# A change to a kernel

A Trainium2 kernel in raw Bass for eight cores. Each change is traced through the code before it is run; then its result is given, and at the end why.

## The inputs

From the reference program:

~~~python
D_MODEL = 1024
BATCH = 1
SEQ = 1024
DEPTH = 1
N_MIXERS = 2
N_CONV_LAYERS = (DEPTH + N_MIXERS - 1) // N_MIXERS
N_ATTN_LAYERS = DEPTH // N_MIXERS
CONV_KERNEL = 31
CONV_EXPAND = 2
HEAD_DIM = 128
HEADS_PER_GROUP = D_MODEL // HEAD_DIM
DILATED_GROUPS = ((128, 1), (512, 4), (2048, 16))
N_GROUPS = len(DILATED_GROUPS)
N_TOTAL_HEADS = N_GROUPS * HEADS_PER_GROUP
GROUP_WIDTH = HEADS_PER_GROUP * HEAD_DIM
QKV_WIDTH = N_GROUPS * 3 * GROUP_WIDTH
BLOCK = 128
ALIBI_MAX = 8.0
D_FF = 2816
FFN_KERNEL = 3
EPS = 1e-6
kernel_name = "hybrid_conformer_dilated_attn_convffn"
_drawn_inputs = setup_inputs
def setup_inputs(seed: int = 0) -> dict:
    key = jax.random.key(seed)
    ks = jax.random.split(key, 24)
    f32 = jnp.float32
    nrm = lambda k, shape, scale: jax.random.normal(k, shape, f32) * scale
    D, Lc, La = D_MODEL, N_CONV_LAYERS, N_ATTN_LAYERS
    return {
        "x": jax.random.normal(ks[0], (BATCH, SEQ, D), f32),
        "norm_mix": 1.0 + nrm(ks[1], (DEPTH, D), 0.02),
        "norm_ffn": 1.0 + nrm(ks[2], (DEPTH, D), 0.02),
        "cm_w_in": nrm(ks[3], (Lc, D, CONV_EXPAND * D), D ** -0.5),
        "cm_b_in": nrm(ks[4], (Lc, CONV_EXPAND * D), 0.02),
        "cm_dw": nrm(ks[5], (Lc, CONV_KERNEL, D), CONV_KERNEL ** -0.5),
        "cm_dw_b": nrm(ks[6], (Lc, D), 0.02),
        "cm_ln_g": 1.0 + nrm(ks[7], (Lc, D), 0.02),
        "cm_ln_b": nrm(ks[8], (Lc, D), 0.02),
        "cm_w_out": nrm(ks[9], (Lc, D, D), D ** -0.5),
        "cm_b_out": nrm(ks[10], (Lc, D), 0.02),
        "at_w_qkv": nrm(ks[11], (La, D, QKV_WIDTH), D ** -0.5),
        "at_q_norm": 1.0 + nrm(ks[12], (La, N_TOTAL_HEADS, HEAD_DIM), 0.02),
        "at_k_norm": 1.0 + nrm(ks[13], (La, N_TOTAL_HEADS, HEAD_DIM), 0.02),
        "at_w_out": nrm(ks[14], (La, GROUP_WIDTH, D), GROUP_WIDTH ** -0.5),
        "ff_w_up": nrm(ks[15], (DEPTH, D, 2 * D_FF), D ** -0.5),
        "ff_dw": nrm(ks[16], (DEPTH, FFN_KERNEL, 2 * D_FF), FFN_KERNEL ** -0.5),
        "ff_dw_b": nrm(ks[17], (DEPTH, 2 * D_FF), 0.02),
        "ff_w_down": nrm(ks[18], (DEPTH, D_FF, D), D_FF ** -0.5),
    }
def setup_inputs(seed=0):
    import zlib
    import numpy as np
    out = dict(_drawn_inputs(seed))
    spreads = {}
    factors = {'norm_mix': 4.163,
     'norm_ffn': 4.129,
     'cm_b_in': 4.276,
     'cm_ln_g': 4.179,
     'cm_ln_b': 5.058,
     'cm_b_out': 3.004,
     'ff_dw_b': 4.381,
     'cm_dw_b': 5.21}
    for name, (base, spread) in spreads.items():
        noise = np.random.default_rng([zlib.crc32(name.encode()), seed]).standard_normal(out[name].shape)
        drawn = base * np.exp(spread * noise) if base else spread * noise
        out[name] = __import__('jax').numpy.asarray(drawn.astype(out[name].dtype))
    for name, factor in factors.items():
        out[name] = (out[name] * factor).astype(out[name].dtype)
    return out
~~~

## The kernel

This version passes the check below.

~~~python
from contextlib import ExitStack
import concourse.bass as bass
from concourse import mybir
F32 = mybir.dt.float32
F32R = mybir.dt.float32r
ALU = mybir.AluOpType
ACT = mybir.ActivationFunctionType
P = 128
EPS = 1e-6
CORES = 8
PE_TILES = (6, 7)
SHIFTS, GROUP = 4, 32
def column_layout(KT, TAPS, NP, FFK):
    at, n = {}, 0
    for name, size in (("norm_mix", KT), ("norm_ffn", KT), ("b_in", 2 * KT), ("dw_b", KT), ("ln_g", KT), ("ln_b", KT),
                       ("b_out", KT), ("halo_mask", FFK - 1), ("dw", KT * TAPS), ("ff_dw", 2 * NP * FFK),
                       ("ff_dw_b", 2 * NP)):
        at[name] = n
        n += size
    return at, n
def conformer_ffn_core(nc, x, early_in, cols_in, diag_in, gate_in, value_in, w_in, w_out, w_up, w_down, out, TAPS, FFK):
    T, D = out.shape
    KT = D // P
    NP = w_up.shape[0]
    W = x.shape[2] * 2 // KT
    TC = T + FFK - 1
    PAD = TAPS - 1
    HALO = W - T
    assert HALO == PAD + FFK - 1 and T == P and KT == 8 and w_in.shape[0] == KT - 1
    at, NCOLS = column_layout(KT, TAPS, NP, FFK)
    EARLY = at["dw"]
    ROUNDS = -(-TAPS // SHIFTS)
    GROUPS = P // GROUP
    SPAN = TC + SHIFTS * (ROUNDS - 1)
    assert SPAN + SHIFTS - 1 == W + 1
    FIRST_TAPS = (18, 18, 18, 18, 18, 19, TAPS, TAPS)
    DVE_TILES = tuple(c for c in range(KT) if c not in PE_TILES)
    POOL_SUMS = [0]
    for taps in FIRST_TAPS:
        POOL_SUMS.append(POOL_SUMS[-1] + max(TAPS - taps - 1, 0))
    PRODUCTS_BEFORE = (0, 4, 15, 25, 35, 45, 56, 66)
    SQUARES_AFTER = (64, 73)
    SQUARED_LATE = (4, 5, 6, 7)
    COPIES_AFTER = (69, 76)
    GLU_AT = {0: {16: 1}, 1: {9: 2}, 2: {8: 3}, 3: {3: 4, 14: 5}, 4: {8: 6}, 5: {8: 7}}
    JOIN_AT, JOIN_POOL_AT = 1, 5
    RING = 6
    LOAD_COLS, LOADS, KEEP_WARM = 512, 7, 13
    RESIDUALS_FIRST = 4
    SQUARES_FOLDED = {3: (1, 2, 3), 4: (4,), 5: (5,), 6: (6,)}
    SHIFT_TILES, SHIFT_AFTER = (0, 1, 2), 5
    SHIFT_PRODUCT = 52
    SHIFTED_LATE, SHIFT_AT = 4, (4, 11)
    BIG, SMALL, UPS_FIRST = 8, 8, 4
    CH = 1
    LAG = 2
    WD = LAG + 1
    NCH = KT // CH
    SUMMED, SUMS_AFTER = (0, 4, 5), 5
    HALVES = (slice(0, KT // 2), slice(KT // 2, KT))
    B_GATE, B_A, B_STAT, B_PECONV = 0, 2, 7, (0, 2)
    B_SPREAD = 6
    B_IDLE = 5
    B_CONV = (4, 5)
    B_MEAN, B_VAR, B_RMS2 = 6, 7, 4
    B_OUT = (0, 1, 2, 3, 4, 5, 4, 5)
    B_DOWN = 6
    UP_BANKS = 6
    ctx = ExitStack()
    with ctx:
        def sb(name, shape, dt=F32):
            return ctx.enter_context(nc.sbuf_tensor(name, shape, dt))
        def sem(name):
            return ctx.enter_context(nc.semaphore(name))
        xT = sb("xT", [P, KT, W])
        sq = sb("sq", [P, KT, W])
        xg = sb("xg", [P, KT, W])
        first_tile = sb("first_tile", [P, 2, W])
        hT = sb("hT", [P, KT, W])
        uT = sb("uT", [P, KT, W + 1])
        vT = sb("vT", [P, KT, TC])
        zT = sb("zT", [P, KT, TC])
        x2T = sb("x2T", [P, KT, TC])
        std = sb("std", [P, W])
        rstd = sb("rstd", [P, W])
        sig = sb("sig", [P, 2, W])
        prods = sb("prods", [P, RING, TC])
        pool_acc = sb("pool_acc", [P, 2, TC])
        pool_sum = sb("pool_sum", [P, 2, TC])
        shifts = sb("shifts", [P, len(PE_TILES), GROUPS, SPAN])
        neg_shift = sb("neg_shift", [P, TC])
        off_sq = sb("off_sq", [P, TC])
        off_sum = sb("off_sum", [P, 2, TC])
        var = sb("var", [P, TC])
        cols = sb("cols", [P, NCOLS])
        ones = sb("ones", [P, P])
        ident = sb("ident", [P, P])
        spread = sb("spread", [P, LOAD_COLS], F32R)
        eps = sb("eps", [P, 1])
        unread = sb("unread", [P, 4])
        diag = sb("diag", [P, len(PE_TILES), ROUNDS * GROUPS * GROUP])
        counts = diag[:, 0, 0:LOAD_COLS].bitcast(mybir.dt.int32)
        big = sb("big", [P, BIG, 2, KT, P])
        small = sb("small", [P, SMALL, D])
        wd_hi = sb("wd_hi", [P, WD, D], F32R)
        wd_lo = sb("wd_lo", [P, WD, D], F32R)
        y_g = sb("y_g", [P, 2, T])
        y_v = sb("y_v", [P, 2, T])
        silu_g = sb("silu_g", [P, 2, T])
        act = sb("act", [P, 2, T])
        act_hi = sb("act_hi", [P, LAG + 1, T], F32R)
        act_lo = sb("act_lo", [P, LAG + 1, T], F32R)
        out_sb = sb("out_sb", [P, D])
        ps = ctx.enter_context(nc.psum_tensor("ps", [P, 8, 512], F32))
        def col(name, n=0):
            o = at[name] + n
            return cols[:, o:o + 1]
        def tap_col(c, j):
            return col("dw", c * TAPS + j)
        x_loaded = [sem(f"x_loaded{n}") for n in range(2)]
        cols_loaded, taps_loaded, stored = sem("cols_loaded"), sem("taps_loaded"), sem("stored")
        gate0_loaded = [sem(f"gate0_loaded{n}") for n in range(2)]
        gate1_loaded = sem("gate1_loaded")
        big_loaded = [sem(f"big_loaded{n}") for n in range(BIG)]
        small_loaded = [sem(f"small_loaded{n}") for n in range(SMALL)]
        ones_ready, ident_zero, ident_ready = sem("ones_ready"), sem("ident_zero"), sem("ident_ready")
        diag_loaded = [sem(f"diag_loaded{n}") for n in range(len(PE_TILES))]
        counts_ready, spread_ready = sem("counts_ready"), sem("spread_ready")
        x_squared = sem("x_squared")
        x_folded, rms1_summed, std1_ready, rstd1_ready, h1_ready = (
            sem("x_folded"), sem("rms1_summed"), sem("std1_ready"), sem("rstd1_ready"), sem("h1_ready"))
        xg_ready, first_scaled = sem("xg_ready"), sem("first_scaled")
        gate_done, a_done, sig_raw, sig_ready, glu_ready = (
            sem("gate_done"), sem("a_done"), sem("sig_raw"), sem("sig_ready"), sem("glu_ready"))
        dve_tap = [sem("dve_tap_even"), sem("dve_tap_odd")]
        dve_conv, dve_joined, product_ready, pool_tap, pe_conv, pe_conv_out = (
            sem("dve_conv"), sem("dve_joined"), sem("product_ready"), sem("pool_tap"), sem("pe_conv"),
            sem("pe_conv_out"))
        shift_summed, shift_ready, shifted, v_squared, off_ready, squares_ready, edge_ready, spread_out, copied, squares_folded, off_folded, late_squares, late_off = (
            sem("shift_summed"), sem("shift_ready"), sem("shifted"), sem("v_squared"),
            sem("off_ready"), sem("squares_ready"), sem("edge_ready"), sem("spread_out"), sem("copied"),
            sem("squares_folded"), sem("off_folded"), sem("late_squares"), sem("late_off"))
        off_squared, centred, var_ready, std_ready, rstd_ready, scaled, z_ready = (
            sem("off_squared"), sem("centred"), sem("var_ready"), sem("std_ready"),
            sem("rstd_ready"), sem("scaled"), sem("z_ready"))
        out_done, x2_ready, x2_squared, x2_folded, rms2_summed, std2_ready, rstd2_raw, rstd2_ready, h2_ready = (
            sem("out_done"), sem("x2_ready"), sem("x2_squared"), sem("x2_folded"), sem("rms2_summed"),
            sem("std2_ready"), sem("rstd2_raw"), sem("rstd2_ready"), sem("h2_ready"))
        x2g_ready, first_up_ready = sem("x2g_ready"), sem("first_up_ready")
        up_g, up_v, g_first, v_first, g_second, v_second, g_taps, v_taps = (
            sem("up_g"), sem("up_v"), sem("g_first"), sem("v_first"), sem("g_second"), sem("v_second"),
            sem("g_taps"), sem("v_taps"))
        silu_ready, act_ready, act_hi_ready, act_lo_ready, wd_hi_ready, wd_lo_ready, down_done = (
            sem("silu_ready"), sem("act_ready"), sem("act_hi_ready"), sem("act_lo_ready"), sem("wd_hi_ready"),
            sem("wd_lo_ready"), sem("down_done"))
        summed = [sem(f"summed{n}") for n in range(2)]
        out_ready = [sem(f"out_ready{n}") for n in range(2)]
        def conv_slot(n, e):
            return ps[:, B_CONV[n % 2], e * 256:e * 256 + TC]
        shifted_ready = {c: (pe_conv_out, n + 1) for n, c in enumerate(PE_TILES)}
        for n, c in enumerate(DVE_TILES):
            shifted_ready[c] = (shifted, 1) if c < SHIFTED_LATE else (dve_conv, n + 1)
        squared = {c: 1 for c in range(SHIFTED_LATE)}
        for n, c in enumerate(SQUARED_LATE):
            squared[c] = n + 2
        def up_tile(p, half):
            return first_tile[:, half, 0:TC] if p == 0 else ps[:, (2 * p + half) % UP_BANKS, 0:TC]
        block = ctx.enter_context(nc.Block())
        @block.sync
        def _(sp):
            def load_big(n, src):
                sp.dma_start(big[:, n % BIG].rearrange("p g k c -> p (g k c)"), src).then_inc(big_loaded[n % BIG], 16)
            def load_small(n, src):
                sp.dma_start(small[:, n % SMALL], src).then_inc(small_loaded[n % SMALL], 16)
            sp.dma_start(xT[:, HALVES[0], :].rearrange("p k w -> p (k w)"), x[0]).then_inc(x_loaded[0], 16)
            sp.dma_start(big[:, 0, 0, HALVES[0]].rearrange("p k c -> p (k c)"), gate_in[0]).then_inc(gate0_loaded[0], 16)
            sp.dma_start(xT[:, HALVES[1], :].rearrange("p k w -> p (k w)"), x[1]).then_inc(x_loaded[1], 16)
            sp.dma_start(big[:, 0, 0, HALVES[1]].rearrange("p k c -> p (k c)"), gate_in[1]).then_inc(gate0_loaded[1], 16)
            sp.dma_start(big[:, 0, 1].rearrange("p k c -> p (k c)"), value_in).then_inc(big_loaded[0], 16)
            sp.dma_start(big[:, 1, 0].rearrange("p k c -> p (k c)"), w_in[0][:, 0:D]).then_inc(gate1_loaded, 16)
            sp.dma_start(cols[:, EARLY:], cols_in).then_inc(taps_loaded, 16)
            sp.dma_start(big[:, 1, 1].rearrange("p k c -> p (k c)"), w_in[0][:, D:]).then_inc(big_loaded[1], 16)
            for c in range(2, KT):
                load_big(c, w_in[c - 1])
            sp.wait_ge(spread_ready, 1)
            for n in range(len(PE_TILES)):
                sp.dma_start(diag[:, n], diag_in[n]).then_inc(diag_loaded[n], 16)
            for m in range(KT):
                load_small(m, w_out[m])
            sp.wait_ge(pe_conv, len(PE_TILES))
            for p in range(BIG):
                sp.wait_ge(a_done, p + 1)
                load_big(KT + p, w_up[p])
                if p >= UPS_FIRST:
                    sp.wait_ge(out_done, p - UPS_FIRST + 1)
                    load_small(KT + p - UPS_FIRST, w_down[p - UPS_FIRST])
            for p in range(BIG - UPS_FIRST, SMALL):
                sp.wait_ge(out_done, p + 1)
                load_small(KT + p, w_down[p])
            for p in range(NP - SMALL):
                if p + BIG < NP:
                    sp.wait_ge(up_v, p + 1)
                    load_big(KT + BIG + p, w_up[p + BIG])
                sp.wait_ge(wd_lo_ready, p + 1)
                load_small(KT + SMALL + p, w_down[p + SMALL])
            sp.wait_ge(out_ready[0], 1)
            sp.dma_start(out[:, 0:D // 2], out_sb[:, 0:D // 2]).then_inc(stored, 16)
            sp.wait_ge(stored, 2 * 16)
        @block.gpsimd
        def _(pool):
            g = nc.gpsimd
            g.iota(counts, pattern=[[7919, LOAD_COLS]], base=-4194304, channel_multiplier=40503).then_inc(counts_ready, 1)
            g.memset(ones[:, :], 1.0 / D).then_inc(ones_ready, 1)
            g.memset(eps[:, :], EPS).then_inc(ones_ready, 1)
            g.memset(ident[:, :], 0.0).then_inc(ident_zero, 1)
            for c in PE_TILES:
                g.memset(uT[:, c, W:], 0.0).then_inc(edge_ready, 1)
            pool.wait_ge(ident_zero, 1)
            g.affine_select(out=ident[:, :], in_=ident[:, :], compare_op=ALU.not_equal, fill=1.0, base=0,
                            pattern=[[-1, P]], channel_multiplier=1).then_inc(ident_ready, 1)
            number = 0
            for c in range(KT):
                count = TAPS - FIRST_TAPS[c]
                for i in range(2, count + 1):
                    pool.wait_ge(product_ready, number + min(i + 1, count))
                    summed_so_far = POOL_SUMS[c] + (i - 2 if i == count else max(i - 3, 0))
                    if summed_so_far:
                        pool.wait_ge(pool_tap, summed_so_far)
                    acc = pool_acc[:, i % 2, :]
                    if i < count:
                        before = prods[:, (number + i - 2) % RING, :] if i < 4 else acc
                        ins = g.tensor_tensor(acc, before, prods[:, (number + i) % RING, :], ALU.add)
                    else:
                        n = DVE_TILES.index(c)
                        if n >= 2:
                            pool.wait_ge(dve_conv, n - 1)
                        dst = pool_sum[:, n % 2, :]
                        ins = g.tensor_tensor(dst, pool_acc[:, 0, :], pool_acc[:, 1, :], ALU.add)
                    ins.then_inc(pool_tap, 1)
                number += count
            pool.wait_ge(v_squared, 1)
            g.tensor_tensor(sq[:, 0:2, 0:TC], sq[:, 0:2, 0:TC], sq[:, 2:4, 0:TC], ALU.add).then_inc(squares_folded, 1)
            pool.wait_ge(squares_folded, 1)
            g.tensor_tensor(sq[:, 0, 0:TC], sq[:, 0, 0:TC], sq[:, 1, 0:TC], ALU.add).then_inc(squares_folded, 1)
            pool.wait_ge(shifted, 1)
            pool.wait_ge(*shifted_ready[4])
            g.tensor_tensor(off_sum[:, 0, :], vT[:, 3, :], vT[:, 4, :], ALU.add).then_inc(off_folded, 1)
            pool.wait_ge(h2_ready, KT)
            for p in range(NP):
                pool.wait_ge(wd_hi_ready, p + 1)
                g.tensor_tensor(wd_lo[:, p % WD, :], small[:, p % SMALL, :], wd_hi[:, p % WD, :].bitcast(F32),
                                ALU.subtract).then_inc(wd_lo_ready, 1)
        @block.scalar
        def _(a):
            s = nc.scalar
            a.dma_start(cols[:, 0:EARLY], early_in).then_inc(cols_loaded, 16)
            a.wait_ge(ones_ready, 2)
            def load_table(func, n):
                s.activation(unread[:, n:n + 1], eps[:, :], func)
            load_table(ACT.Sqrt, 0)
            a.wait_ge(x_loaded[0], 16)
            a.wait_ge(cols_loaded, 16)
            for k in range(KT):
                if k == KT // 2:
                    a.wait_ge(x_loaded[1], 16)
                s.activation(xg[:, k, :], xT[:, k, :], ACT.Copy, scale=col("norm_mix", k)).then_inc(xg_ready, 1)
            a.wait_ge(rms1_summed, 1)
            s.activation(std[:, :], ps[:, B_STAT, 0:W], ACT.Sqrt, bias=eps[:, :]).then_inc(std1_ready, 1)
            load_table(ACT.Sigmoid, 1)
            def sigmoid(c):
                if c == 0:
                    a.wait_ge(first_scaled, 1)
                    gate = first_tile[:, 0, :]
                else:
                    a.wait_ge(gate_done, c + 1)
                    gate = ps[:, B_GATE + c % 2, 0:W]
                if c >= 2:
                    a.wait_ge(glu_ready, c - 1)
                s.activation(sig[:, c % 2, :], gate, ACT.Sigmoid,
                             bias=col("b_in", KT + c)).then_inc(sig_raw, 1)
                a.wait_ge(sig_raw, c + 1)
                s.activation(sig[:, c % 2, 0:HALO], sig[:, c % 2, 0:HALO], ACT.Copy,
                             scale=col("halo_mask")).then_inc(sig_ready, 1)
            products = [(c, i) for c in range(KT) for i in range(TAPS - FIRST_TAPS[c])]
            def product(number):
                c, i = products[number]
                j = FIRST_TAPS[c] + i
                if i == 0:
                    a.wait_ge(glu_ready, c + 1)
                if number >= RING:
                    m, k = products[number - RING]
                    a.wait_ge(pool_tap, POOL_SUMS[m] + (k - 1 if k >= 2 else k + 1))
                s.activation(prods[:, number % RING, :], uT[:, c, j:j + TC], ACT.Copy,
                             scale=tap_col(c, j)).then_inc(product_ready, 1)
            def shift():
                a.wait_ge(shift_summed, 1)
                s.activation(neg_shift[:, :], ps[:, B_MEAN, 0:TC], ACT.Copy,
                             scale=-KT / len(SHIFT_TILES)).then_inc(shift_ready, 1)
            def square(first, end):
                a.wait_ge(*shifted_ready[end - 1])
                s.activation(sq[:, first:end, 0:TC], vT[:, first:end, :], ACT.Square).then_inc(v_squared, 1)
            def copy_shifts(n):
                a.wait_ge(spread_out, n + 1)
                s.activation(shifts[:, n].rearrange("p (b g) t -> p b (g t)", b=2), ps[:, B_SPREAD:B_SPREAD + 2, 0:GROUPS // 2 * SPAN],
                             ACT.Copy).then_inc(copied, 1)
            a.wait_ge(taps_loaded, 16)
            ends = PRODUCTS_BEFORE[1:] + (len(products),)
            for c in range(KT):
                sigmoid(c)
                for number in range(PRODUCTS_BEFORE[c], ends[c]):
                    product(number)
                    if number == SHIFT_PRODUCT:
                        shift()
                    if number == SQUARES_AFTER[0]:
                        square(0, SHIFTED_LATE)
                    if number == SQUARES_AFTER[1]:
                        square(SQUARED_LATE[0], SQUARED_LATE[0] + 1)
                    if number in COPIES_AFTER:
                        copy_shifts(COPIES_AFTER.index(number))
            load_table(ACT.Sqrt, 2)
            for c in SQUARED_LATE[1:]:
                square(c, c + 1)
            a.wait_ge(off_ready, 1)
            s.activation(off_sq[:, :], ps[:, B_MEAN, 0:TC], ACT.Square).then_inc(off_squared, 1)
            a.wait_ge(var_ready, 1)
            s.activation(std[:, 0:TC], var[:, :], ACT.Sqrt, bias=eps[:, :]).then_inc(std_ready, 1)
            for k in range(KT):
                a.wait_ge(scaled, k // CH + 1)
                s.activation(zT[:, k, :], vT[:, k, :], ACT.Silu, scale=col("ln_g", k),
                             bias=col("ln_b", k)).then_inc(z_ready, 1)
            load_table(ACT.Sqrt, 3)
            for m in range(KT):
                a.wait_ge(x2_ready, m + 1)
                s.activation(sq[:, m, 0:TC], x2T[:, m, :], ACT.Square).then_inc(x2_squared, 1)
                s.activation(xg[:, m, 0:TC], x2T[:, m, :], ACT.Copy, scale=col("norm_ffn", m)).then_inc(x2g_ready, 1)
            a.wait_ge(rms2_summed, 1)
            s.activation(std[:, 0:TC], ps[:, B_RMS2, 0:TC], ACT.Sqrt, bias=eps[:, :]).then_inc(std2_ready, 1)
            def split_down(p):
                a.wait_ge(small_loaded[p % SMALL], 16 * (p // SMALL + 2))
                if p >= WD:
                    a.wait_ge(down_done, p - WD + 1)
                s.activation(wd_hi[:, p % WD, :], small[:, p % SMALL, :], ACT.Copy).then_inc(wd_hi_ready, 1)
            for p in range(NP):
                split_down(p)
                for half, y, done, first in ((0, y_g, up_g, g_first), (1, y_v, up_v, v_first)):
                    f = p + half * NP
                    if p == 0:
                        a.wait_ge(first_up_ready, half + 1)
                    else:
                        a.wait_ge(done, p + 1)
                    if p >= 2:
                        a.wait_ge(act_ready, p - 1)
                    s.activation(y[:, p % 2, :], up_tile(p, half)[:, FFK - 1:], ACT.Identity,
                                 scale=col("ff_dw", (FFK - 1) * 2 * NP + f), bias=col("ff_dw_b", f)).then_inc(first, 1)
                a.wait_ge(g_taps, p + 1)
                s.activation(silu_g[:, p % 2, :], y_g[:, p % 2, :], ACT.Silu).then_inc(silu_ready, 1)
                a.wait_ge(act_ready, p + 1)
                if p > LAG:
                    a.wait_ge(down_done, p - LAG)
                s.activation(act_hi[:, p % (LAG + 1), :], act[:, p % 2, :], ACT.Copy).then_inc(act_hi_ready, 1)
            a.wait_ge(summed[1], 1)
            s.activation(out_sb[:, D // 2:], ps[:, B_DOWN + 1, :], ACT.Copy).then_inc(out_ready[1], 1)
            a.wait_ge(out_ready[1], 1)
            a.dma_start(out[:, D // 2:], out_sb[:, D // 2:]).then_inc(stored, 16)
        @block.vector
        def _(dve):
            v = nc.vector
            dve.wait_ge(counts_ready, 1)
            v.tensor_scalar(spread[:, :], counts, 0.6180339, None, ALU.mult).then_inc(spread_ready, 1)
            def square(tiles):
                v.tensor_tensor(sq[:, tiles, :], xT[:, tiles, :], xT[:, tiles, :], ALU.mult).then_inc(x_squared, 1)
            def fold(first, tiles):
                v.tensor_tensor(sq[:, first:first + tiles, :], sq[:, first:first + tiles, :],
                                sq[:, first + tiles:first + 2 * tiles, :], ALU.add).then_inc(x_folded, 1)
            dve.wait_ge(x_loaded[0], 16)
            square(HALVES[0])
            dve.wait_ge(x_squared, 1)
            fold(0, 2)
            dve.wait_ge(x_folded, 1)
            fold(0, 1)
            dve.wait_ge(x_loaded[1], 16)
            square(HALVES[1])
            dve.wait_ge(x_squared, 2)
            fold(KT // 2, 2)
            def scale_first(half, bank, done):
                dve.wait_ge(done, 1)
                v.tensor_tensor(first_tile[:, half, :], ps[:, bank, 0:W], rstd[:, :],
                                ALU.mult).then_inc(first_scaled, 1)
            def scale_x(tiles):
                v.tensor_tensor(hT[:, tiles, :], xg[:, tiles, :], rstd[:, :].unsqueeze(1).broadcast_to([P, KT // 2, W]),
                                ALU.mult).then_inc(h1_ready, 1)
            def glu(c):
                dve.wait_ge(sig_ready, c + 1)
                if c == 0:
                    dve.wait_ge(first_scaled, 2)
                    value = first_tile[:, 1, :]
                else:
                    dve.wait_ge(a_done, c + 1)
                    value = ps[:, B_A + c % 2, 0:W]
                v.scalar_tensor_tensor(out=uT[:, c, 0:W], in0=value, scalar=col("b_in", c),
                                       in1=sig[:, c % 2, :], op0=ALU.add, op1=ALU.mult).then_inc(glu_ready, 1)
            next_glu = [0]
            def glu_up_to(c):
                while next_glu[0] <= c:
                    glu(next_glu[0])
                    next_glu[0] += 1
            dve.wait_ge(std1_ready, 1)
            v.reciprocal(rstd[:, :], std[:, :]).then_inc(rstd1_ready, 1)
            dve.wait_ge(rstd1_ready, 1)
            dve.wait_ge(cols_loaded, 16)
            dve.wait_ge(xg_ready, KT // 2)
            scale_x(HALVES[0])
            scale_first(0, B_GATE, gate_done)
            dve.wait_ge(xg_ready, KT)
            scale_x(HALVES[1])
            scale_first(1, B_A, a_done)
            glu_up_to(0)
            def join(n, ends):
                c = DVE_TILES[n]
                for e in range(2):
                    dve.wait_ge(dve_tap[e], ends[e])
                other = conv_slot(n, FIRST_TAPS[c] % 2)
                v.tensor_tensor(vT[:, c, :], vT[:, c, :], other, ALU.add).then_inc(dve_joined, 1)
            def join_pool(n):
                c = DVE_TILES[n]
                dve.wait_ge(dve_joined, n + 1)
                dve.wait_ge(pool_tap, POOL_SUMS[c + 1])
                v.tensor_tensor(vT[:, c, :], vT[:, c, :], pool_sum[:, n % 2, :], ALU.add).then_inc(dve_conv, 1)
            dve.wait_ge(taps_loaded, 16)
            taps_done = [0, 0]
            for n, c in enumerate(DVE_TILES):
                glu_up_to(c)
                dve.wait_ge(glu_ready, c + 1)
                ends = tuple(taps_done)
                taps = FIRST_TAPS[c]
                for j in range(taps):
                    e = j % 2
                    if j >= 2:
                        dve.wait_ge(dve_tap[e], taps_done[e])
                    elif n >= 2:
                        dve.wait_ge(dve_joined, n - 1)
                    acc, src, w = conv_slot(n, e), uT[:, c, j:j + TC], tap_col(c, j)
                    if j == 0:
                        ins = v.tensor_scalar(acc, src, w, col("dw_b", c), ALU.mult, ALU.add)
                    elif j == 1 and c >= SHIFTED_LATE:
                        dve.wait_ge(shift_ready, 1)
                        ins = v.scalar_tensor_tensor(out=acc, in0=src, scalar=w, in1=neg_shift[:, :], op0=ALU.mult,
                                                     op1=ALU.add)
                    elif j == 1:
                        ins = v.tensor_scalar(acc, src, w, None, ALU.mult)
                    else:
                        dst = vT[:, c, :] if j == taps - 1 else acc
                        ins = v.scalar_tensor_tensor(out=dst, in0=src, scalar=w, in1=acc, op0=ALU.mult, op1=ALU.add)
                    ins.then_inc(dve_tap[e], 1)
                    taps_done[e] += 1
                    if n and j == JOIN_AT:
                        join(n - 1, ends)
                    if n and j == JOIN_POOL_AT:
                        join_pool(n - 1)
                    if (c, j) == SHIFT_AT:
                        dve.wait_ge(shift_ready, 1)
                        dve.wait_ge(dve_conv, n)
                        v_n = vT[:, 0:SHIFTED_LATE, :]
                        v.tensor_tensor(v_n, v_n, neg_shift[:, :].unsqueeze(1).broadcast_to([P, SHIFTED_LATE, TC]),
                                        ALU.add).then_inc(shifted, 1)
                    if j in GLU_AT.get(c, {}):
                        glu_up_to(GLU_AT[c][j])
            join(n, taps_done)
            join_pool(n)
            assert next_glu[0] == KT
            def pe_out(n):
                c = PE_TILES[n]
                dve.wait_ge(pe_conv, n + 1)
                v.scalar_tensor_tensor(out=vT[:, c, :], in0=ps[:, B_PECONV[n], 0:TC], scalar=col("dw_b", c),
                                       in1=neg_shift[:, :], op0=ALU.add, op1=ALU.add).then_inc(pe_conv_out, 1)
            pe_out(0)
            dve.wait_ge(dve_conv, len(DVE_TILES))
            dve.wait_ge(pe_conv_out, 1)
            v.tensor_tensor(off_sum[:, 1, :], vT[:, 5, :], vT[:, 6, :], ALU.add).then_inc(late_off, 1)
            for n, c in enumerate((5, 6)):
                dve.wait_ge(v_squared, squared[c])
                if n:
                    dve.wait_ge(late_squares, n)
                v.tensor_tensor(sq[:, 4, 0:TC], sq[:, 4, 0:TC], sq[:, c, 0:TC], ALU.add).then_inc(late_squares, 1)
            pe_out(1)
            def over_tiles(ap, width=TC):
                return ap.unsqueeze(1).broadcast_to([P, CH, width])
            dve.wait_ge(squares_ready, 1)
            dve.wait_ge(off_squared, 1)
            v.tensor_tensor(var[:, :], ps[:, B_VAR, 0:TC], off_sq[:, :], ALU.subtract).then_inc(var_ready, 1)
            for n in range(NCH):
                v_n = vT[:, n * CH:(n + 1) * CH, :]
                v.tensor_tensor(v_n, v_n, over_tiles(ps[:, B_MEAN, 0:TC]), ALU.subtract).then_inc(centred, 1)
                if n == 0:
                    dve.wait_ge(std_ready, 1)
                    v.reciprocal(rstd[:, 0:TC], std[:, 0:TC]).then_inc(rstd_ready, 1)
                    dve.wait_ge(rstd_ready, 1)
                dve.wait_ge(centred, n + 1)
                v.tensor_tensor(v_n, v_n, over_tiles(rstd[:, 0:TC]), ALU.mult).then_inc(scaled, 1)
            for m in range(KT):
                dve.wait_ge(out_done, m + 1)
                v.scalar_tensor_tensor(out=x2T[:, m, :], in0=ps[:, B_OUT[m], 0:TC], scalar=col("b_out", m),
                                       in1=xT[:, m, PAD:], op0=ALU.add, op1=ALU.add).then_inc(x2_ready, 1)
                for k in SQUARES_FOLDED.get(m, ()):
                    dve.wait_ge(x2_squared, k + 1)
                    if k > 1:
                        dve.wait_ge(x2_folded, k - 1)
                    v.tensor_tensor(sq[:, 0, 0:TC], sq[:, 0, 0:TC], sq[:, k, 0:TC], ALU.add).then_inc(x2_folded, 1)
            dve.wait_ge(std2_ready, 1)
            dve.wait_ge(scaled, NCH)
            v.reciprocal(rstd[:, 0:TC], std[:, 0:TC]).then_inc(rstd2_raw, 1)
            o = at["halo_mask"]
            dve.wait_ge(rstd2_raw, 1)
            v.tensor_tensor(rstd[:, 0:FFK - 1], rstd[:, 0:FFK - 1], cols[:, o:o + FFK - 1], ALU.mult).then_inc(rstd2_ready, 1)
            dve.wait_ge(rstd2_ready, 1)
            dve.wait_ge(x2_ready, KT)
            for k in range(KT):
                v.scalar_tensor_tensor(out=hT[:, k, 0:TC], in0=x2T[:, k, :], scalar=col("norm_ffn", k),
                                       in1=rstd[:, 0:TC], op0=ALU.mult, op1=ALU.mult).then_inc(h2_ready, 1)
            for half, done in ((0, up_g), (1, up_v)):
                dve.wait_ge(done, 1)
                v.tensor_tensor(up_tile(0, half), ps[:, half, 0:TC], rstd[:, 0:TC], ALU.mult).then_inc(first_up_ready, 1)
            for p in range(NP):
                for half, y, first, second, taps in ((0, y_g, g_first, g_second, g_taps),
                                                     (1, y_v, v_first, v_second, v_taps)):
                    f, up = p + half * NP, up_tile(p, half)
                    y_p = y[:, p % 2, :]
                    dve.wait_ge(first, p + 1)
                    v.scalar_tensor_tensor(out=y_p, in0=up[:, 1:1 + T], scalar=col("ff_dw", 2 * NP + f), in1=y_p,
                                           op0=ALU.mult, op1=ALU.add).then_inc(second, 1)
                    dve.wait_ge(second, p + 1)
                    v.scalar_tensor_tensor(out=y_p, in0=up[:, 0:T], scalar=col("ff_dw", f), in1=y_p,
                                           op0=ALU.mult, op1=ALU.add).then_inc(taps, 1)
                dve.wait_ge(silu_ready, p + 1)
                dve.wait_ge(v_taps, p + 1)
                if p >= 2:
                    dve.wait_ge(act_lo_ready, p - 1)
                v.tensor_tensor(act[:, p % 2, :], silu_g[:, p % 2, :], y_v[:, p % 2, :], ALU.mult).then_inc(act_ready, 1)
                dve.wait_ge(act_hi_ready, p + 1)
                v.tensor_tensor(act_lo[:, p % (LAG + 1), :], act[:, p % 2, :], act_hi[:, p % (LAG + 1), :].bitcast(F32),
                                ALU.subtract).then_inc(act_lo_ready, 1)
            dve.wait_ge(summed[0], 1)
            v.tensor_copy(out_sb[:, 0:D // 2], ps[:, B_DOWN, :]).then_inc(out_ready[0], 1)
        @block.tensor
        def _(pe):
            mm = nc.tensor.matmul
            def keep_busy(times):
                for n in range(times):
                    mm(ps[:, B_IDLE, 0:LOAD_COLS], spread[:, 0:P], spread[:, :], start=True, stop=True)
            pe.wait_ge(spread_ready, 1)
            keep_busy(LOADS)
            def rms1():
                pe.wait_ge(ones_ready, 2)
                for n, k in enumerate(SUMMED):
                    pe.wait_ge(x_folded, 3 if n else 2)
                    ins = mm(ps[:, B_STAT, 0:W], ones[:, :], sq[:, k, :], start=(n == 0), stop=(n == len(SUMMED) - 1))
                ins.then_inc(rms1_summed, 1)
            def spread_shifts(n):
                c = PE_TILES[n]
                if n == 0:
                    pe.wait_ge(ident_ready, 1)
                    pe.wait_ge(edge_ready, len(PE_TILES))
                else:
                    pe.wait_ge(copied, n)
                pe.wait_ge(glu_ready, c + 1)
                for g in range(GROUPS):
                    for s in range(SHIFTS):
                        to = slice(s * GROUP, (s + 1) * GROUP)
                        b, first = B_SPREAD + g // 2, g % 2 * SPAN
                        ins = mm(ps[to, b, first:first + SPAN], ident[:, g * GROUP:(g + 1) * GROUP], uT[:, c, s:s + SPAN],
                                 start=True, stop=True, skip_group_check=True)
                ins.then_inc(spread_out, 1)
            def convolve(n, rounds):
                bank = B_PECONV[n]
                if rounds[0] == 0:
                    pe.wait_ge(diag_loaded[n], 16)
                    pe.wait_ge(copied, n + 1)
                for q in rounds:
                    for g in range(GROUPS):
                        to, m = slice(g * GROUP, (g + 1) * GROUP), (q * GROUPS + g) * GROUP
                        ins = mm(ps[to, bank, 0:TC], diag[:, n, m:m + GROUP],
                                 shifts[:, n, g, q * SHIFTS:q * SHIFTS + TC], start=(q == 0), stop=(q == ROUNDS - 1),
                                 skip_group_check=True)
                if rounds[-1] == ROUNDS - 1:
                    ins.then_inc(pe_conv, 1)
            for c in range(KT):
                for half, bank, signal in ((0, B_GATE, gate_done), (1, B_A, a_done)):
                    if c == KT - 1 and half:
                        spread_shifts(0)
                    if c == 1 and half == 0:
                        pe.wait_ge(gate1_loaded, 16)
                    elif c or half:
                        pe.wait_ge(big_loaded[c], 16)
                    if c >= 2:
                        pe.wait_ge(glu_ready, c - 1)
                    for k in range(KT):
                        if c == half == 0:
                            pe.wait_ge(gate0_loaded[k * 2 // KT], 16)
                            pe.wait_ge(xg_ready, k + 1)
                        if c == 1 and half == 0:
                            pe.wait_ge(h1_ready, k * 2 // KT + 1)
                        ins = mm(ps[:, bank + c % 2, 0:W], big[:, c % BIG, half, k, :], (hT if c else xg)[:, k, :],
                                 start=(k == 0), stop=(k == KT - 1))
                        if c == half == 0 and k == SUMS_AFTER:
                            rms1()
                    ins.then_inc(signal, 1)
                if c == SHIFT_AFTER:
                    pe.wait_ge(dve_conv, len(SHIFT_TILES))
                    for k in SHIFT_TILES:
                        ins = mm(ps[:, B_MEAN, 0:TC], ones[:, :], vT[:, k, :], start=(k == SHIFT_TILES[0]),
                                 stop=(k == SHIFT_TILES[-1]))
                    ins.then_inc(shift_summed, 1)
            def stats():
                pe.wait_ge(off_folded, 1)
                mm(ps[:, B_MEAN, 0:TC], ones[:, :], off_sum[:, 0, :], start=True, stop=False)
                pe.wait_ge(late_off, 1)
                mm(ps[:, B_MEAN, 0:TC], ones[:, :], off_sum[:, 1, :], start=False, stop=False)
                pe.wait_ge(squares_folded, 2)
                mm(ps[:, B_VAR, 0:TC], ones[:, :], sq[:, 0, 0:TC], start=True, stop=False)
                pe.wait_ge(late_squares, 2)
                mm(ps[:, B_VAR, 0:TC], ones[:, :], sq[:, 4, 0:TC], start=False, stop=False)
                pe.wait_ge(*shifted_ready[KT - 1])
                mm(ps[:, B_MEAN, 0:TC], ones[:, :], vT[:, KT - 1, :], start=False, stop=True).then_inc(off_ready, 1)
                pe.wait_ge(v_squared, squared[KT - 1])
                mm(ps[:, B_VAR, 0:TC], ones[:, :], sq[:, KT - 1, 0:TC], start=False, stop=True).then_inc(squares_ready, 1)
            convolve(0, range(ROUNDS // 2))
            spread_shifts(1)
            convolve(0, range(ROUNDS // 2, ROUNDS))
            convolve(1, range(ROUNDS))
            stats()
            keep_busy(KEEP_WARM)
            def out_tile(m, k):
                ins = mm(ps[:, B_OUT[m], 0:TC], small[:, m, k * P:(k + 1) * P], zT[:, k, :],
                         start=(k == 0), stop=(k == KT - 1))
                if k == KT - 1:
                    ins.then_inc(out_done, 1)
            for m in range(KT // 2):
                pe.wait_ge(small_loaded[m], 16)
            for k in range(KT):
                pe.wait_ge(z_ready, k + 1)
                for m in range(KT // 2):
                    out_tile(m, k)
            for m in range(KT // 2, KT):
                pe.wait_ge(small_loaded[m], 16)
                if m >= 6:
                    pe.wait_ge(x2_ready, m - 1)
                for k in range(KT):
                    out_tile(m, k)
            def residual(tiles):
                for k in tiles:
                    pe.wait_ge(x2_ready, k + 1)
                    n = k * P % 512
                    mm(ps[:, B_DOWN + k * P // 512, n:n + P], x2T[:, k, FFK - 1:], ident[:, :], start=(n == 0), stop=False,
                       is_transpose=True, skip_group_check=True)
            pe.wait_ge(x2_folded, KT - 2)
            mm(ps[:, B_RMS2, 0:TC], ones[:, :], sq[:, 0, 0:TC], start=True, stop=False)
            pe.wait_ge(ident_ready, 1)
            residual(range(RESIDUALS_FIRST))
            pe.wait_ge(x2_squared, KT)
            mm(ps[:, B_RMS2, 0:TC], ones[:, :], sq[:, KT - 1, 0:TC], start=False, stop=True).then_inc(rms2_summed, 1)
            residual(range(RESIDUALS_FIRST, KT))
            def up(p):
                pe.wait_ge(big_loaded[p % BIG], 16 * (p // BIG + 2))
                for half, signal, free in ((0, up_g, g_taps), (1, up_v, v_taps)):
                    if p >= UP_BANKS // 2:
                        pe.wait_ge(free, p - UP_BANKS // 2 + 1)
                    for k in range(KT):
                        h2 = hT[:, k, 0:TC]
                        if p == 0:
                            pe.wait_ge(x2g_ready, k + 1)
                            h2 = xg[:, k, 0:TC]
                        elif p == 1 and half == 0:
                            pe.wait_ge(h2_ready, k + 1)
                        ins = mm(ps[:, (2 * p + half) % UP_BANKS, 0:TC], big[:, p % BIG, half, k, :], h2,
                                 start=(k == 0), stop=(k == KT - 1))
                    ins.then_inc(signal, 1)
            def down(p, banks=(0, 1)):
                pe.wait_ge(wd_lo_ready, p + 1)
                pe.wait_ge(act_hi_ready, p + 1)
                for n in banks:
                    c = slice(n * 512, (n + 1) * 512)
                    for i, (lhs, rhs) in enumerate(((act_hi, wd_hi), (act_hi, wd_lo), (act_lo, wd_hi))):
                        if i == 2:
                            pe.wait_ge(act_lo_ready, p + 1)
                        ins = mm(ps[:, B_DOWN + n, :], lhs[:, p % (LAG + 1), :], rhs[:, p % WD, c], start=False,
                                 stop=(p == NP - 1 and i == 2), skip_group_check=True)
                    if p == NP - 1:
                        ins.then_inc(summed[n], 1)
                return ins
            for p in range(NP):
                up(p)
                if p >= LAG:
                    down(p - LAG).then_inc(down_done, 1)
            for p in range(NP - LAG, NP):
                down(p)
def kernel(x, norm_mix, norm_ffn, cm_w_in, cm_b_in, cm_dw, cm_dw_b, cm_ln_g, cm_ln_b, cm_w_out, cm_b_out,
           at_w_qkv, at_q_norm, at_k_norm, at_w_out, ff_w_up, ff_dw, ff_dw_b, ff_w_down):
    import numpy as np
    import concourse.bacc as bacc
    from concourse.bass_utils import run_bass_kernel_spmd
    seq, d = x.shape[1:]
    taps, ffk, ff = cm_dw.shape[1], ff_dw.shape[1], ff_w_down.shape[1]
    kt, npair, t = d // P, ff // P, seq // CORES
    halo = taps - 1 + ffk - 1
    w = t + halo
    def columns(vec):
        return np.asarray(vec).reshape(-1, P).T
    w_in = np.asarray(cm_w_in)[0].reshape(kt, P, 2, kt, P)[:, :, ::-1].transpose(3, 1, 2, 0, 4).reshape(kt, P, -1)
    w_out = np.asarray(cm_w_out)[0].reshape(kt, P, kt, P).transpose(2, 1, 0, 3).reshape(kt, P, -1)
    w_up = np.asarray(ff_w_up)[0].reshape(kt, P, 2, npair, P).transpose(3, 1, 2, 0, 4).reshape(npair, P, -1)
    w_down = np.asarray(ff_w_down)[0].reshape(npair, P, d)
    gate, value = w_in[0][:, :d].reshape(P, 2, d // 2).transpose(1, 0, 2), w_in[0][:, d:]
    dw = np.asarray(cm_dw)[0].reshape(taps, kt, P).transpose(2, 1, 0)
    rounds = -(-taps // SHIFTS)
    diag = np.zeros((len(PE_TILES), SHIFTS, GROUP, rounds, P // GROUP, GROUP), np.float32)
    row = np.arange(GROUP)
    for n, c in enumerate(PE_TILES):
        for j in range(taps):
            diag[n, j % SHIFTS, row, j // SHIFTS, :, row] = dw[:, c, j].reshape(-1, GROUP).T
    shared = {k: np.ascontiguousarray(v) for k, v in
              (("diag", diag.reshape(len(PE_TILES), P, -1)), ("gate", gate), ("value", value), ("w_in", w_in[1:]), ("w_out", w_out), ("w_up", w_up), ("w_down", w_down))}
    x_padded = np.concatenate([np.zeros((halo, d), np.float32), np.asarray(x)[0]], axis=0)
    in_maps = []
    for core in range(CORES):
        mask = np.full((P, ffk - 1), 0.0 if core == 0 else 1.0, np.float32)
        table = np.concatenate(
            [columns(norm_mix), columns(norm_ffn), columns(cm_b_in), columns(cm_dw_b), columns(cm_ln_g),
             columns(cm_ln_b), columns(cm_b_out), mask, dw.reshape(P, -1), columns(ff_dw), columns(ff_dw_b)], axis=1)
        early = column_layout(kt, taps, npair, ffk)[0]["dw"]
        x_core = x_padded[core * t:core * t + w].reshape(w, 2, kt // 2, P).transpose(1, 3, 2, 0).reshape(2, P, -1)
        arrays = {"x": np.ascontiguousarray(x_core), "early": np.ascontiguousarray(table[:, :early]),
                  "cols": np.ascontiguousarray(table[:, early:]), **shared}
        in_maps.append({f"in_{k}": v for k, v in arrays.items()})
    nc = bacc.Bacc("TRN2", target_bir_lowering=False)
    aps = {k: nc.dram_tensor(f"in_{k}", v.shape, F32, kind="ExternalInput").ap() for k, v in arrays.items()}
    out = nc.dram_tensor("out", (t, d), F32, kind="ExternalOutput").ap()
    conformer_ffn_core(nc, aps["x"], aps["early"], aps["cols"], aps["diag"], aps["gate"], aps["value"], aps["w_in"],
                       aps["w_out"], aps["w_up"], aps["w_down"], out, taps, ffk)
    r = run_bass_kernel_spmd(nc, in_maps, core_ids=list(range(CORES)))
    return np.concatenate([r.results[core]["out"] for core in range(CORES)], axis=0).reshape(x.shape)
~~~

## The check

Each version is built for the chip and then run in the instruction-level simulator with its race detector on. The run must end, and the outputs must be finite and agree with the reference within bounds. A version can fail by a data race, a semaphore race, a deadlock, NaN or inf, wrong values, a read of memory that it has not written, or a refusal by the build. The simulator fills memory that was never written with NaN and refuses most reads of bytes that still belong to an earlier tile.

## Change 1, to the kernel above

~~~diff
--- before.py
+++ after.py
@@ -59,7 +59,7 @@
     SUMMED, SUMS_AFTER = (0, 4, 5), 5
     HALVES = (slice(0, KT // 2), slice(KT // 2, KT))
     B_GATE, B_A, B_STAT, B_PECONV = 0, 2, 7, (0, 2)
-    B_SPREAD = 6
+    B_SPREAD = ((6, 7, 0, 2), (6, 7, 1, 3))
     B_IDLE = 5
     B_CONV = (4, 5)
     B_MEAN, B_VAR, B_RMS2 = 6, 7, 4
@@ -301,8 +301,10 @@
                 s.activation(sq[:, first:end, 0:TC], vT[:, first:end, :], ACT.Square).then_inc(v_squared, 1)
             def copy_shifts(n):
                 a.wait_ge(spread_out, n + 1)
-                s.activation(shifts[:, n].rearrange("p (b g) t -> p b (g t)", b=2), ps[:, B_SPREAD:B_SPREAD + 2, 0:GROUPS // 2 * SPAN],
-                             ACT.Copy).then_inc(copied, 1)
+                for first in (0, 2):
+                    b, end = B_SPREAD[n][first], B_SPREAD[n][first + 1]
+                    s.activation(shifts[:, n, first:first + 2, :], ps[:, b:end + 1:end - b, 0:SPAN],
+                                 ACT.Copy).then_inc(copied, 1)
             a.wait_ge(taps_loaded, 16)
             ends = PRODUCTS_BEFORE[1:] + (len(products),)
             for c in range(KT):
@@ -561,20 +563,20 @@
                     pe.wait_ge(ident_ready, 1)
                     pe.wait_ge(edge_ready, len(PE_TILES))
                 else:
-                    pe.wait_ge(copied, n)
+                    pe.wait_ge(copied, 2 * n)
                 pe.wait_ge(glu_ready, c + 1)
-                for g in range(GROUPS):
-                    for s in range(SHIFTS):
-                        to = slice(s * GROUP, (s + 1) * GROUP)
-                        b, first = B_SPREAD + g // 2, g % 2 * SPAN
-                        ins = mm(ps[to, b, first:first + SPAN], ident[:, g * GROUP:(g + 1) * GROUP], uT[:, c, s:s + SPAN],
+                for d in range(SHIFTS):
+                    for g in range(GROUPS):
+                        s = (g + d) % SHIFTS
+                        rows, to = slice(g * GROUP, (g + 1) * GROUP), slice(s * GROUP, (s + 1) * GROUP)
+                        ins = mm(ps[to, B_SPREAD[n][g], 0:SPAN], ident[rows, rows], uT[rows, c, s:s + SPAN],
                                  start=True, stop=True, skip_group_check=True)
                 ins.then_inc(spread_out, 1)
             def convolve(n, rounds):
                 bank = B_PECONV[n]
                 if rounds[0] == 0:
                     pe.wait_ge(diag_loaded[n], 16)
-                    pe.wait_ge(copied, n + 1)
+                    pe.wait_ge(copied, 2 * (n + 1))
                 for q in rounds:
                     for g in range(GROUPS):
                         to, m = slice(g * GROUP, (g + 1) * GROUP), (q * GROUPS + g) * GROUP
~~~

### Trace

1. The diff by hunk:
   - `B_SPREAD` changes from base bank 6 to one bank per group: n=0 has (6, 7, 0, 2), n=1 has (6, 7, 1, 3).
   - `copy_shifts(n)` goes from one ScalarE copy to two, each from a stepped pair of PSUM banks into `shifts[:, n, first:first + 2, :]`. Each adds 1 to `copied`.
   - `spread_shifts` waits on `copied` 2n instead of n. Its 16 matmuls now have K=32 (`ident[rows, rows]`, `uT[rows, c, ...]`), a new order, and columns 0:SPAN of bank `B_SPREAD[n][g]`.
   - `convolve` waits on `copied` 2(n+1) instead of n+1.

2. Sizes. TAPS=31, FFK=3, T=128, so TC=130, HALO=32, W=160, ROUNDS=8, SPAN=130+28=158. A row of 158 fp32 is 632 bytes, inside a 2 KiB bank. `uT` is W+1=161 wide, and the furthest read, s=3, ends at 161. In bounds.

3. Does each K=32 product give the old values? Old: `ident[:, g*32:(g+1)*32]` selected rows g*32+m of `uT` over K=128. New: `ident[rows, rows]` is the diagonal 32x32 block, so out[m, t] = uT[g*32+m, c, s+t], placed at partition s*32+m. The terms dropped were zeros times other rows. For g=0..3 at a given d, s=(g+d)%4: d=0 gives (0,0),(1,1),(2,2),(3,3); d=1 gives (0,1),(1,2),(2,3),(3,0); d=3 ends at g=3, s=2. All 16 pairs appear once, so all 128 partitions of each bank are written. Same values.

4. Is the operand form legal? `lhsT` and `rhs` start at the same partition 0/32/64/96, and the output starts at 0/32/64/96. The Trainium skill's TensorE page takes the row tile from the operands' start and the column tile from the output's start at exactly those four values, and reports a 4x4 arrangement with K=M=32. `ident` is fully written by `affine_select`, and the wait `pe.wait_ge(ident_ready, 1)` stands at n=0. The `uT` tail column comes from the memsets covered by `edge_ready` 2, and columns 0:W from `glu_ready` c+1. Closed.

5. Can different row tiles meet in one bank? The Trainium skill's PSUM page warns that writes from different row tiles to one bank and quadrant collide. Here row tile g writes only `B_SPREAD[n][g]`, and the four entries of each tuple are distinct. Within a bank only row tile g writes, to four different quadrants. Each `start=True` clears bits only of the written quadrant, and nothing accumulates. Between n=0 and n=1, banks 6 and 7 keep the same row tiles, and `copied` 2 lies between. No collision.

6. Are banks 0 and 2 free for `spread_shifts(0)`? It is issued at c=7 after the gate matmuls (bank 0+1=1) and before the value matmuls (bank 2+1=3). Banks 0 and 2 hold the gate and value of c=6. The PE has `pe.wait_ge(glu_ready, c + 1)` with c=6, so 7. `glu(6)` reads bank 2 and follows `sig_ready` 7, which follows the sigmoid's read of bank 0. Both readers are finished. Bank 1, possibly still unread, is not in the tuple; bank 3 is written afterwards. Closed.

7. Banks 6 and 7 at that point: bank 6 was last read by `shift()` after product 52. `sigmoid(6)` is on the same ScalarE queue after product 55, and `glu(6)` needs it. ScalarE is strict FIFO by the skill, and its chained `sig_raw` completes behind that read. Bank 7 was `B_STAT`, read before `std1_ready`. Closed.

8. Banks 1 and 3 for `spread_shifts(1)`: `glu_ready` 8 for c=7 covers the sigmoid's read of bank 1 and glu's read of bank 3. It is issued midway through `convolve(0)`, whose partial sum sits open in bank 0 after rounds 0..3. Does any new `start=True` clear that group's bits? The targets are 6, 7, 1, 3; bank 0 is absent. Had the n=0 tuple been reused, the sum would have been lost; it is not.

9. Does `convolve` overwrite an uncopied spread? `convolve(0)` writes bank 0, which held group 2 of n=0, after `copied` 2. Increment 1 is the copy of banks 6, 7 and increment 2 the copy of banks 0, 2, so both are done. `convolve(1)` writes bank 2 after `copied` 4. `stats()` writes 6 and 7 after that too. `pe_out(0)` on VectorE reads bank 0 once `pe_conv` is 1; the concurrent ScalarE copy for n=1 reads 6, 7, 1, 3. Disjoint.

10. Semaphore counts. Total on `copied` is 4. Increments 3 and 4 follow `spread_out` 2, which follows the PE's wait for 2; so a wait for 2 cannot be met by later increments. The increments come from one in-order engine. No other line waits on `copied`. `spread_out` still rises once per n, on the last matmul (d=3, g=3). With row tiles concurrent, could that fire before an earlier one ends? The TensorE page states MATMULs start and complete in program order and that one increment on the last tile is sound. Closed.

11. The stepped slices: first=0 gives 6:8:1, banks 6 and 7. First=2 gives 0:3:2 for n=0, banks 0 and 2, and 1:4:2 for n=1, banks 1 and 3. Each input is [128, 2, 158], as is `shifts[:, n, first:first + 2, :]`. Element step is 512 or 1024, within 16 bits. Partition stays in dim 0. ScalarE may read PSUM this way, staying on the same partition across banks. If a detector took the span between banks, the inside bank is 1 for n=0 (gate 7, written earlier on PE and read earlier on ScalarE) and 2 for n=1 (written next only after `copied` 4). Whether the builder accepts a slice step is not shown in the kernel, though access patterns are step and count pairs.

12. Deadlock? `copy_shifts(0)` sits after product 69, once `sigmoid(7)` is issued; that needs only the gate of 7, earlier than the spread on PE. `spread_shifts(0)` needs `glu(6)`, reached on VectorE at tile 4, tap 8. `glu(7)` at tile 5, tap 8 needs the value of 7, behind the spread only. `copy_shifts(1)` after product 76 needs `spread_out` 2, hence `copied` 2 and glu 8. The product ring needs pool progress, which does not wait on `copied`. No cycle.

13. Later use of the newly touched banks: `out_tile` writes 0 to 3 after `z_ready`, downstream of both copies on ScalarE and of `pe_out`. Closed.

14. Weighing: no fault met. The riskiest new access is the spread for n=1 into banks 1 and 3 beside the open sum in bank 0; `pe.wait_ge(glu_ready, c + 1)` and the separate tuple close it. Residual risk is builder handling of the stepped slice and the inferred row tile. The forecast is a pass.

Verdict before the run: it passes the check (chance of passing: 88 in 100).

### Result

The version passed the check.

## Why change 1 passed

A near version failed with a data race:

~~~text
PsumBankConflict: PSUM bank conflict (core 0): PE WRITE(ps) and the earlier PE WRITE(ps) both use PSUM bank 6, partitions 32-63, and nothing orders them: the earlier instruction is PE instruction #135 and engine PE is only synchronized with PE instructions through #125. PSUM collision: two Tensor Engine matmuls from different row tiles (stationary operands at SBUF partitions 32 and 0, tiling mode 32x32) write the same PSUM bank quadrant (partitions 32-63 and 32-63) without ordering. The PE array runs different row tiles of one tiling mode concurrently; on trn2 this is NRT error 1004 (PSUM_COLLISION) at 4 or more fp32 columns per matmul and silently wrong sums at 1-2 columns.
[cut]
~~~

From that version to this one:

~~~diff
--- before.py
+++ after.py
@@ -60,5 +60,5 @@
     HALVES = (slice(0, KT // 2), slice(KT // 2, KT))
     B_GATE, B_A, B_STAT, B_PECONV = 0, 2, 7, (0, 2)
-    B_SPREAD = 6
+    B_SPREAD = ((6, 7, 0, 2), (6, 7, 1, 3))
     B_IDLE = 5
     B_CONV = (4, 5)
@@ -302,6 +302,8 @@
             def copy_shifts(n):
                 a.wait_ge(spread_out, n + 1)
-                s.activation(shifts[:, n].rearrange("p (b g) t -> p b (g t)", b=2), ps[:, B_SPREAD:B_SPREAD + 2, 0:GROUPS // 2 * SPAN],
-                             ACT.Copy).then_inc(copied, 1)
+                for first in (0, 2):
+                    b, end = B_SPREAD[n][first], B_SPREAD[n][first + 1]
+                    s.activation(shifts[:, n, first:first + 2, :], ps[:, b:end + 1:end - b, 0:SPAN],
+                                 ACT.Copy).then_inc(copied, 1)
             a.wait_ge(taps_loaded, 16)
             ends = PRODUCTS_BEFORE[1:] + (len(products),)
@@ -562,5 +564,5 @@
                     pe.wait_ge(edge_ready, len(PE_TILES))
                 else:
-                    pe.wait_ge(copied, n)
+                    pe.wait_ge(copied, 2 * n)
                 pe.wait_ge(glu_ready, c + 1)
                 for d in range(SHIFTS):
@@ -568,6 +570,5 @@
                         s = (g + d) % SHIFTS
                         rows, to = slice(g * GROUP, (g + 1) * GROUP), slice(s * GROUP, (s + 1) * GROUP)
-                        b, first = B_SPREAD + g // 2, g % 2 * SPAN
-                        ins = mm(ps[to, b, first:first + SPAN], ident[rows, rows], uT[rows, c, s:s + SPAN],
+                        ins = mm(ps[to, B_SPREAD[n][g], 0:SPAN], ident[rows, rows], uT[rows, c, s:s + SPAN],
                                  start=True, stop=True, skip_group_check=True)
                 ins.then_inc(spread_out, 1)
@@ -576,5 +577,5 @@
                 if rounds[0] == 0:
                     pe.wait_ge(diag_loaded[n], 16)
-                    pe.wait_ge(copied, n + 1)
+                    pe.wait_ge(copied, 2 * (n + 1))
                 for q in rounds:
                     for g in range(GROUPS):
~~~

The place most easily broken is `spread_shifts`. Its matmuls now take 32 rows, `ident[rows, rows]`, so group g is row tile g, and four row tiles are at work in one loop. The rule that decides the case is on the Trainium skill's PSUM page and repeated in the message: two row tiles of one tiling mode must not write one bank and quadrant unordered; matmul queue order is not enough.

`B_SPREAD = ((6, 7, 0, 2), (6, 7, 1, 3))` with `ps[to, B_SPREAD[n][g], 0:SPAN]` gives each g its own bank, so a bank sees one row tile in each spread.

The near version had `b, first = B_SPREAD + g // 2, g % 2 * SPAN` with base 6: groups 0 and 1 shared bank 6 at different columns. At d=0, g=1, s=1 the stationary rows start at 32 and the output is partitions 32-63; at d=1, g=0, s=1 the rows start at 0 with the same output. That fits the message: bank 6, partitions 32-63, stationary operands at 32 and 0. Separate columns did not help.

The kernel before the change also put two groups in bank 6, but `ident[:, g * GROUP:(g + 1) * GROUP]` used all 128 rows, leaving no separate row tiles. A chip run of the near version is not run.

The trace in hindsight. The forecast was right. Step 5 decided it: one row tile per bank, which is the line the near version lacked. Step 12 is false in two places. Of `sigmoid(7)` it says "that needs only the gate of 7"; the code also has `a.wait_ge(glu_ready, c - 1)`, a wait for 6. Of the value of 7 it says "behind the spread only"; those matmuls also wait for `big_loaded[7]` and `glu_ready` 6. Its finding of no cycle stands. Step 11 left open whether the builder takes a stepped bank slice; the pass settles that for the build and simulator.

To carry over. When a full-height matmul is cut into row tiles, list for each PSUM bank and quadrant which row tiles write it, and give each row tile its own bank; disjoint columns do not separate them.
